# A change to a kernel

A Trainium2 kernel in Tile for eight cores. Each change is traced through the code before it is run; then its result is given, and at the end why.

## The inputs

From the reference program:

~~~python
D_MODEL = 1024
BATCH = 1
SEQ = 256
DEPTH = 2
GRID_W = 64
CTX_LEN = 256
F_GROUPS = 4
F_DIM = 64
F_WIDTH = F_GROUPS * F_DIM
A_HEADS = 4
A_DH = 64
A_DV = 2 * A_DH
A_QK_WIDTH = A_HEADS * 2 * A_DH
A_WIDTH = A_HEADS * A_DV
Q_BLOCK = 128
ROPE_BASE = 10000.0
G_GROUPS = 4
G_DIM = 64
G_WIDTH = G_GROUPS * G_DIM
CHUNK = 128
MIX_WIDTH = F_WIDTH + A_WIDTH + G_WIDTH
IN_COLS = F_WIDTH + 2 * A_QK_WIDTH + A_WIDTH + 2 * G_WIDTH
COL_SPLITS = [F_WIDTH, F_WIDTH + A_QK_WIDTH, F_WIDTH + 2 * A_QK_WIDTH, F_WIDTH + 2 * A_QK_WIDTH + A_WIDTH]
N_EXPERTS = 16
N_EXPERT_GROUPS = 4
EXPERTS_PER_GROUP = N_EXPERTS // N_EXPERT_GROUPS
TOP_K = 2
D_EXPERT = 512
LN_EPS = 1e-5
RMS_EPS = 1e-5
DEEPNORM_ALPHA = (2 * DEPTH) ** 0.25
DEEPNORM_BETA = (8 * DEPTH) ** -0.25
kernel_name = "hybrid_fourier_diffattn_sgu_moe_dit"
_drawn_inputs = setup_float32
def setup_float32(seed: int = 0) -> dict:
    key = jax.random.key(0)
    ks = jax.random.split(key, 22)
    D = D_MODEL
    f32 = jnp.float32
    def nrm(k, shape, scale):
        return jax.random.normal(k, shape, f32) * scale
    return {
        "x": nrm(ks[0], (BATCH, SEQ, D), 1.0),
        "c": nrm(ks[1], (BATCH, D), 1.0),
        "ctx": nrm(ks[2], (BATCH, CTX_LEN, D), 1.0),
        "c_ctx": nrm(ks[3], (D,), 1.0),
        "w_ada": nrm(ks[4], (DEPTH, D, 6 * D), 0.5 * D ** -0.5),
        "b_ada": nrm(ks[5], (DEPTH, 6 * D), 0.02),
        "w_in": nrm(ks[6], (DEPTH, D, IN_COLS), D ** -0.5),
        "w_fourier": nrm(ks[7], (DEPTH, F_GROUPS, F_DIM, F_DIM), F_DIM ** -0.5),
        "diff_lambda": nrm(ks[8], (DEPTH, 4, A_DH), 0.1),
        "diff_subln": 1.0 + nrm(ks[9], (DEPTH, A_DV), 0.02),
        "sgu_ln_g": 1.0 + nrm(ks[10], (DEPTH, G_WIDTH), 0.02),
        "sgu_ln_b": nrm(ks[11], (DEPTH, G_WIDTH), 0.02),
        "sgu_w": nrm(ks[12], (DEPTH, G_GROUPS, CHUNK, CHUNK), CHUNK ** -0.5),
        "sgu_b": 1.0 + nrm(ks[13], (DEPTH, G_GROUPS, CHUNK), 0.02),
        "w_out": nrm(ks[14], (DEPTH, MIX_WIDTH, D), DEEPNORM_BETA * MIX_WIDTH ** -0.5),
        "ln_g": 1.0 + nrm(ks[15], (DEPTH, 2, D), 0.02),
        "ln_b": nrm(ks[16], (DEPTH, 2, D), 0.02),
        "w_router": nrm(ks[17], (D, N_EXPERTS), D ** -0.5),
        "router_bias": nrm(ks[18], (N_EXPERTS,), 0.01),
        "moe_w1": nrm(ks[19], (DEPTH, N_EXPERTS, D, D_EXPERT), D ** -0.5),
        "moe_w3": nrm(ks[20], (DEPTH, N_EXPERTS, D, D_EXPERT), D ** -0.5),
        "moe_w2": nrm(ks[21], (DEPTH, N_EXPERTS, D_EXPERT, D), DEEPNORM_BETA * D_EXPERT ** -0.5),
    }
def setup_float32(seed=0):
    import zlib
    import numpy as np
    out = dict(_drawn_inputs(seed))
    spreads = {}
    factors = {'b_ada': 2.833,
     'diff_lambda': 8.0,
     'diff_subln': 25.701,
     'sgu_ln_g': 44.147,
     'sgu_ln_b': 36.405,
     'sgu_b': 38.259}
    for name, (base, spread) in spreads.items():
        noise = np.random.default_rng([zlib.crc32(name.encode()), seed]).standard_normal(out[name].shape)
        drawn = base * np.exp(spread * noise) if base else spread * noise
        out[name] = jnp.asarray(drawn.astype(out[name].dtype))
    for name, factor in factors.items():
        out[name] = (out[name] * factor).astype(out[name].dtype)
    return out
def setup_inputs():
    return {k: jnp.asarray(v).astype(jnp.bfloat16) for k, v in setup_float32(0).items()}
~~~

## The kernel

This version passes the check below. Parts that the changes do not touch are left out, as marked.

~~~python
import math
import numpy as np
import ml_dtypes
from concourse import mybir
import concourse.bass as bass
F32 = mybir.dt.float32
BF = mybir.dt.bfloat16
A = mybir.AluOpType
AF = mybir.ActivationFunctionType
X = mybir.AxisListType.X
GROUPS = [list(range(8))]
# ... lines 12 to 18 stand in the diff
        "w_ada": (None, None, SHARD),
        "b_ada": (None, SHARD),
# ... lines 21 to 24 left out
def _consts():
    bf = ml_dtypes.bfloat16
    ident = np.eye(128, dtype=np.float32)
# ... lines 28 to 51 left out
    cs = np.zeros((128, 2, 256), np.float32)
# ... lines 53 to 65 left out
    disp = np.zeros((128, 6, 128), np.float32)
    p = np.arange(128)
    for i, T in enumerate((64, 32)):
        same = (p[:, None] // T) == (p[None, :] // T)
# ... lines 70 to 73 left out
def kernel(tc, ins, outs):
    nc = tc.nc
    V, S, G, P = nc.vector, nc.scalar, nc.gpsimd, nc.tensor
# ... lines 77 to 81 left out
    pid = nc.partition_id()
# ... lines 83 to 86 left out
    cp = es.enter_context(tc.sbuf_pool(name="const", bufs=1))
# ... lines 88 to 90 left out
    sp = es.enter_context(tc.psum_pool(name="pss", bufs=1))
    tp = es.enter_context(tc.psum_pool(name="pst", bufs=2))
    def dma(out, in_, gate=None, q=None):
        d = (q or nc.sync).dma_start(out=out, in_=in_)
        if gate is not None:
            tc.add_manual_dep(d.ins, gate.ins.name,
# ... lines 97 to 99 left out
    def sdma(out, in_):
        return dma(out, in_, q=nc.scalar)
    def mm(out, lhsT, rhs, start, stop):
        return P.matmul(out, lhsT, rhs, start=start, stop=stop)
    def interleaved(items):
        o, w, r = items[0][:3]
        first = mm(o, w, r, True, False)
        with tc.issue_after(first.ins):
            for i, it in enumerate(items[1:]):
                mm(it[0], it[1], it[2], False, i == len(items) - 2)
    def bank(dt=F32):
        return pp.tile([128, 512], F32, name="bank")
    S.preload_act_table_set("natural_log_exp_and_others")
# ... lines 113 to 123 stand in the diff
        w = ins["w_ada"][l].rearrange("(a p) f -> p a f", p=128)
        for k in range(2):
            dma(t[:, k * 4:(k + 1) * 4], w[:, k * 4:(k + 1) * 4], gate)
        return t
    wada0 = ada_load(0)
    xr = ap.tile([128, 4, 1024], BF, name="xr", tag="b8", bufs=4)
    dma(xr[:, 0:2, :], ins["x"][0].rearrange("(c p) d -> p c d", p=128))
    dma(xr[:, 2:4, :], ins["ctx"][0].rearrange("(c p) d -> p c d", p=128))
    def win_load(l):
        t = wp.tile([128, 8, 832], BF, name="win")
        w = ins["w_in"][l].rearrange("(a p) f -> p a f", p=128)
        def keys(gate=None):
            dma(t[:, :, 192:320], w[:, :, bass.ds(768 + hh * 128, 128)], gate)
        def rest(gate=None):
            dma(t[:, :, 64:192], w[:, :, bass.ds(256 + hh * 128, 128)], gate)
            dma(t[:, :, 448:704], w[:, :, 2048:2304], gate)
            dma(t[:, :, 704:832], w[:, :, bass.ds(1792 + ss * 128, 128)], gate)
            dma(t[:, :, 320:448], w[:, :, bass.ds(1280 + hh * 128, 128)], gate)
            dma(t[:, :, 0:64], w[:, :, bass.ds(hh * 64, 64)], gate)
        return t, keys, rest
# ... lines 144 to 146 left out
    sdma(tab[:], tab_d[bass.ds(ss, 1), :, :].rearrange("o p f -> (o p) f"))
    cs = tab[:, 0:512].rearrange("p (k t) -> p k t", k=2)
    csq = tab[:, 512:768].rearrange("p (k t) -> p k t", k=2)
    def gdma(out, in_):
# ... lines 151 to 160 stand in the diff
        dma(ta[:], w[256:768, :].rearrange("(a p) f -> p a f", p=128), gate)
        ts = wp.tile([128, 2, 1024], BF, name="wos")
        dma(ts[:], w[768:1024, :].rearrange("(a p) f -> p a f", p=128), gate)
        tf = wp.tile([64, 4, 1024], BF, name="wof")
        dma(tf[:], w[0:256, :].rearrange("(a p) f -> p a f", p=64), gate)
        return ta, ts, tf
    def w1_load(l, e, gate):
        t = wp.tile([128, 8, 512], BF, name=f"w1_{e}")
        dma(t[:], ins["moe_w1"][l, e].rearrange("(a p) f -> p a f", p=128), gate)
        return t
    def w3_load(l, e, gate):
        t = wp.tile([128, 8, 512], BF, name=f"w3_{e}")
        dma(t[:], ins["moe_w3"][l, e].rearrange("(a p) f -> p a f", p=128), gate)
        return t
    def w2_load(l, e, gate):
        t = wp.tile([128, 4, 1024], BF, name=f"w2_{e}")
        dma(t[:], ins["moe_w2"][l, e].rearrange("(a p) f -> p a f", p=128), gate)
        return t
# ... lines 179 to 186 stand in the diff
    S.activation(cth[:], tps[:, 0:16], AF.Exp, scale=-1.0)
    V.tensor_scalar(cth[:], cth[:], 1.0, None, A.add)
# ... lines 189 to 205 stand in the diff
        interleaved([(ps[:, i * 2:i * 2 + 2], wada[:, k, i * 128:(i + 1) * 128], cact[:, :, k], k == 7)
                     for kh in range(2) for i in range(6) for k in range(kh * 4, kh * 4 + 4)])
        ms = ap.tile([128, 6, 2], F32, name=f"ms{l}")
        gate_ms[0] = V.tensor_tensor(ms[:], ps[:, 0:12].rearrange("p (i s) -> p i s", s=2),
# ... lines 210 to 222 left out
    dft = cp.tile([128, 2, 2, 128], BF, name="dft")
    dlr = cp.tile([128, 2, 4, 64], BF, name="dlr")
    wrb = cp.tile([128, 8, 16], BF, name="wrb")
    rbb = cp.tile([128, 16], BF, name="rbb")
# ... lines 227 to 232 stand in the diff
        late_dma(gln[:, :, 1, :], ins["sgu_ln_b"][:, bass.ds(ss * 128, 128)].unsqueeze(0).to_broadcast([128, 2, 128]))
        for gg in range(2):
            late_dma(bsb[gg * 64:(gg + 1) * 64, :, :],
# ... lines 236 to 260 stand in the diff
        s2 = ap.tile([128, 8, 2], F32, name=f"s2_{l}")
        V.tensor_scalar(s2[:], md[:, 4], 1.0, None, A.add)
        a2 = ap.tile([128, 8, 2], F32, name=f"a2_{l}")
        V.tensor_tensor(a2[:], s2[:], lng[:, l, 0, :].unsqueeze(2).to_broadcast([128, 8, 2]), A.mult)
        b2 = ap.tile([128, 8, 2], F32, name=f"b2_{l}")
        V.tensor_tensor(b2[:], s2[:], lnb[:, l, 0, :].unsqueeze(2).to_broadcast([128, 8, 2]), A.mult)
        V.tensor_tensor(b2[:], b2[:], md[:, 3], A.add)
        return s1, a2, b2
# ... lines 269 to 286 stand in the diff
    wrf = cp.tile([128, 8, 16], F32, name="wrf")
    rbf = cp.tile([128, 16], F32, name="rbf")
    def late_prep():
        dl2 = cp.tile([128, 2, 2, 64], F32, name="dl2")
        dlv = dlr[:].rearrange("p l (a b) d -> p l a b d", a=2)
        for l in range(2):
            V.tensor_tensor(dl2[:, l], dlv[:, l, :, 0, :], dlv[:, l, :, 1, :], A.mult)
        dls = cp.tile([128, 4], F32, name="dls")
        V.tensor_reduce(dls[:], dl2[:].rearrange("p l a d -> p (l a) d"), X, A.add)
        S.activation(dls[:], dls[:], AF.Exp)
        for l in range(2):
            li = 0.8 - 0.6 * math.exp(-0.3 * l)
            V.scalar_tensor_tensor(nlam[:, l:l + 1], dls[:, 2 * l + 1:2 * l + 2], -li, dls[:, 2 * l:2 * l + 1],
                                   A.add, A.subtract)
        G.tensor_copy(wrf[:], wrb[:])
        G.tensor_copy(rbf[:], rbb[:])
    def prep_l(l):
        ps = bank()
# ... lines 305 to 311 stand in the diff
    def a2a(dst, src):
        with tc.collective(replica_groups=GROUPS, shared_outs=[dst], sems=1) as c:
# ... lines 314 to 375 stand in the diff
                eb = ap.tile([128, 2, 512], BF, name=f"e{st}", tag=f"at{st}")
                ls = ap.tile([128, 2], F32, name=f"ls{st}")
                es = []
                for c in range(2):
                    sps = sp.tile([128, 512], F32, name="sps", bufs=2)
# ... lines 381 to 400 stand in the diff
            zps = zb = None
            for st, (nk, k0, ls, es) in enumerate(pieces):
                V.reciprocal(ls[:], ls[:])
# ... lines 404 to 413 left out
                if st == 0:
# ... lines 415 to 417 left out
                    for ci in range(2 * ns):
                        mm(zps[:, ci * 128:(ci + 1) * 128], fT[:, ci * 128:(ci + 1) * 128], ccw[:, l, :], True, True)
                    zb = ap.tile([128, 4, 128], BF, name="zb")
                    S.copy(zb[:, 0:2 * ns, :].rearrange("p a b -> p (a b)"), zps[:, 0:nf])
# ... lines 422 to 430 stand in the diff
                    mm(ops[:, st * 128:(st + 1) * 128], vb[:, o0 + kt, :], aT[:, kt, :], kt == 0, kt == n - 1)
            sq = ap.tile([128, 256], BF, name="osq")
            S.activation(sq[:, 0:nq], ops[:, 0:nq], AF.Square)
# ... lines 434 to 448 left out
            V.tensor_tensor(vnb[:], vn[:], gln[:, l, 1, :], A.add)
            mps = sp.tile([128, 512], F32, name="sps", bufs=2)
# ... lines 451 to 456 stand in the diff
            for st in range(ns):
                V.scalar_tensor_tensor(snd_a[:, :, st * 16:(st + 1) * 16],
                                       ops[:, st * 128:(st + 1) * 128].rearrange("p (r j) -> p r j", j=16),
# ... lines 460 to 472 left out
        return rcv_s, rcv_a
    def bcm(t, T):
# ... lines 475 to 481 stand in the diff
            S.activation(zz[:, hs, 1, :], z[:, hs], AF.Square)
            S.copy(zz[:, hs, 0, :], z[:, hs])
        ps = bank()
        for dt in range(8):
            mm(ps[:, 0:2 * T], on1024, zz[:, dt, :, :].rearrange("p a t -> p (a t)"), dt == 0, dt == 7)
        sq = ap.tile([128, T], F32, name="lsq", tag="lsq")
# ... lines 488 to 506 stand in the diff
            res_gate[0] = V.tensor_tensor(zh, mmps[:, hs].rearrange("p a (s t) -> p a s t", s=ns),
                                          g[:, hs, 0:ns].unsqueeze(3).to_broadcast([128, 4, ns, n]), A.mult)
# ... lines 509 to 515 stand in the diff
        ps = bank()
        o = ps[:, 0:8 * T].rearrange("p (a t) -> p a t", a=8)
        rcv_s, rcv_a = rcv
# ... lines 519 to 526 left out
        for m in range(8):
            mc = slice(m * 128, (m + 1) * 128)
            for g in range(4):
                items.append((o[:, m, :], wof[:, g, mc],
                              rcv_s[0:64, 2 * g:2 * g + 2, 16:16 + fa].rearrange("p c (s j) -> p s c j", j=16)))
            for q in range(2):
# ... lines 533 to 556 stand in the diff
        with tc.collective(replica_groups=GROUPS, shared_outs=[htok[:]], sems=1) as c:
# ... lines 558 to 566 stand in the diff
        V.reciprocal(sc[:], sc[:])
        sel = ap.tile([128, 16], F32, name="sel")
        V.tensor_tensor(sel[:], sc[:], rbf[:], A.add)
# ... lines 570 to 576 left out
        gs = ap.tile([128, 4], F32, name="gs")
        gs2 = ap.tile([128, 4], F32, name="gs2")
        V.tensor_tensor(gs[:], hv_[:, :, 0], hv_[:, :, 1], A.add)
        V.tensor_tensor(gs2[:], mv_[:, :, 0], mv_[:, :, 1], A.max)
# ... lines 581 to 588 stand in the diff
        V.max(t8[:], sel[:])
        mk = ap.tile([128, 16], BF, name="mk")
        V.tensor_scalar(mk[:], sel[:], t8[:, 1:2], None, A.is_ge)
        nmk = ap.tile([128, 16], F32, name="nmk")
        V.tensor_scalar(nmk[:], sel[:], t8[:, 1:2], 10000.0, A.is_lt, A.mult)
# ... lines 594 to 600 stand in the diff
        V.reciprocal(gm[:], gm[:])
        gsd = ap.tile([128, 8, 6], F32, name=f"gsd{l}", tag="gsd")
        V.tensor_scalar(gsd[:, :, 0:2], gsel[:].rearrange("p (d e) -> p d e", e=2), gm[:, 0:1], None, A.mult)
        V.tensor_tensor(gsd[:, :, 2:4], nmk[:].rearrange("p (d e) -> p d e", e=2),
# ... lines 605 to 612 stand in the diff
        per = 8 // nb
        iota = disp[:, 4:6, :].rearrange("p a b -> p (a b)")
        cap = 192 if ns == 2 else 128
        V.tensor_tensor(pads[0][:, 8:16, :], gr[:, 1:9, 4:6], gr[:, 0:8, 4:6], A.add)
        V.tensor_tensor(pads[1][:, 8:16, :], pads[0][:, 8:16, :], pads[0][:, 6:14, :], A.add)
        V.tensor_tensor(pads[2][:, 8:16, :], pads[1][:, 8:16, :], pads[1][:, 4:12, :], A.add)
        pos = ap.tile([128, 8, 2], F32, name="pos")
# ... lines 620 to 625 stand in the diff
            tail = C > 128
            nch = 3 if tail else 2
            if base:
                pk_ = ap.tile([128, 8, 2], F32, name="posk")
                V.tensor_scalar(pk_[:], pos[:], float(-base), None, A.add)
            else:
                pk_ = pos
# ... lines 633 to 643 stand in the diff
            i = 0
            for kk in range(per):
                pb = [bank() for _ in range(nb)]
# ... lines 647 to 653 left out
            at = ap.tile([128, 2, 4, C], BF, name="at", tag="at1")
# ... lines 655 to 660 left out
            def slots():
                gsp = sp.tile([128, 512], F32, name="sps", bufs=2)
                for c, ps_, e, sl in chunks:
                    for r in range(8):
# ... lines 665 to 671 stand in the diff
                                P.transpose(tps[ps_, r * T:(r + 1) * T], oh[0:T, r, e, sl], ident[0:T, 0:T],
                                            tile_position=(0, ps_.start))
                    S.copy(st_[:, c, :], tps[:, 0:N])
            for e in range(2):
                w1, w3, w2 = wts[e]
                for hm in range(2):
# ... lines 678 to 684 left out
                    th = ap.tile([128, 2 * C], F32, name="th", tag="th", bufs=2)
# ... lines 686 to 689 left out
                    V.tensor_tensor(th[:], th[:], p1[:, 0:2 * C], A.mult)
                    V.tensor_tensor(at[:, e, 2 * hm:2 * hm + 2, :].rearrange("p m s -> p (m s)"), th[:],
                                    p3[:, 0:2 * C], A.mult)
# ... lines 693 to 700 stand in the diff
                for d2 in range(2):
                    yp = bank()
# ... lines 703 to 712 left out
            for m in range(8):
# ... lines 714 to 718 left out
                if base:
                    V.tensor_tensor(dst, src, dst, A.add)
                elif m % 2:
                    V.tensor_copy(dst, src)
# ... lines 723 to 733 stand in the diff
        ps = bank()
        for hf in range(2):
# ... lines 736 to 738 left out
    grs = []
# ... lines 740 to 743 left out
    pads = []
# ... lines 745 to 750 left out
    for st in range(2):
        V.tensor_copy(qs[:, :, st, :], hT5[:, :, st, bass.ds(ss, 1), :].rearrange("p a o t -> p a (o t)"))
    gsx = ap.tile([128, 8, 128], BF, name="gsx", tag="zz")
    V.tensor_copy(gsx[:], hT[:, :, bass.ds(hh * 128, 128)])
    rcv = stage_a(0, win0, lambda dt, c0, n: hT[:, dt, c0 * 128:(c0 + n) * 128],
                  lambda dt: qs[:, dt, :, :].rearrange("p s t -> p (s t)"),
# ... lines 757 to 774 stand in the diff
        s1_1, a2_1, b2_1 = derive(1, md1)
        an = ap.tile([128, 8, 2], F32, name="an")
        bn = ap.tile([128, 8, 2], F32, name="bn")
        V.tensor_tensor(an[:], s1_1[:], lng[:, 0, 1, :].unsqueeze(2).to_broadcast([128, 8, 2]), A.mult)
# ... lines 779 to 801 stand in the diff
    c1 = hh % 2
# ... lines 803 to 809 stand in the diff
            return hag5[:, c0, dt, :, :]
# ... lines 811 to 828 stand in the diff
    fin = ap.tile([128, 8, 256], BF, name="fin", tag="b8", bufs=4)
# ... lines 830 to 836 left out
~~~

## The check

Each version is built for the chip and then run in the instruction-level simulator with its race detector on. The run must end, and the outputs must be finite and agree with the reference within bounds. A version can fail by a data race, a semaphore race, a deadlock, NaN or inf, wrong values, a read of memory that it has not written, or a refusal by the build. The simulator fills memory that was never written with NaN and refuses most reads of bytes that still belong to an earlier tile. Tile gives a tile its slot at its first write; tiles of one tag take their slots in the order in which the code first writes them, while other ready work may be reordered; a deadlock over slots is found when the kernel is built.

## Change 1, to the kernel above

~~~diff
--- before.py
+++ after.py
@@ -12,7 +12,6 @@
 ALPHA = 4.0 ** 0.25
 LN_EPS = 1e-5
 RMS_EPS = 1e-5
-OVERFLOW = False
 SHARD = ("core_a", "core_b", "hbm")
 def input_shard_spec():
     return {
@@ -113,11 +112,12 @@
     epsc = cp.tile([128, 1], F32, name="epsc")
     V.memset(epsc[:], LN_EPS)
     pk = cp.tile([128, 768], BF, name="pk")
-    crow = cp.tile([16, 128], BF, name="crow")
-    rows = cp.tile([80, 128], BF, name="rows")
+    crow = cp.tile([28, 128], BF, name="crow")
+    rows = cp.tile([66, 128], BF, name="rows")
     dma(crow[0:8, :], ins["c"][0, :].rearrange("(a p) -> a p", p=128))
     sdma(crow[8:16, :], ins["c_ctx"][:].rearrange("(a p) -> a p", p=128))
     sdma(pk[:], pack_d[:, :])
+    sdma(crow[16:28, :], ins["b_ada"][:, :].rearrange("l (a p) -> (l a) p", p=128))
     ident, rotT, on1024, on128, ones, cc = [pk[:, i * 128:(i + 1) * 128] for i in range(6)]
     def ada_load(l, gate=None):
         t = wp.tile([128, 8, 768], BF, name="wada")
@@ -151,10 +151,13 @@
         return dma(out, in_, q=nc.gpsimd)
     def late_dma(out, in_):
         return dma(out, in_, gate_ms[0])
-    gdma(rows[0:12, :], ins["b_ada"][:, :].rearrange("l (a p) -> (l a) p", p=128))
-    gdma(rows[12:44, :], ins["ln_g"][:, :, :].rearrange("l k (a p) -> (l k a) p", p=128))
-    gdma(rows[44:76, :], ins["ln_b"][:, :, :].rearrange("l k (a p) -> (l k a) p", p=128))
-    gdma(rows[76:78, :], ins["diff_subln"][:, :])
+    gdma(rows[0:32, :], ins["ln_g"][:, :, :].rearrange("l k (a p) -> (l k a) p", p=128))
+    gdma(rows[32:64, :], ins["ln_b"][:, :, :].rearrange("l k (a p) -> (l k a) p", p=128))
+    gdma(rows[64:66, :], ins["diff_subln"][:, :])
+    xor_ = cp.tile([64, 1024], BF, name="xor_")
+    for st, nm_ in enumerate(("x", "ctx")):
+        for c in range(2):
+            gdma(xor_[st * 32 + c * 16:st * 32 + (c + 1) * 16, :], ins[nm_][0, bass.ds(pid * 16 + c * 128, 16), :])
     def wout_load(l, gate):
         w = ins["w_out"][l]
         ta = wp.tile([128, 4, 1024], BF, name="woa")
@@ -179,8 +182,9 @@
     def rsqrt(out, in_, eps):
         S.activation(out, in_, AF.Ln, bias=eps)
         S.activation(out, out, AF.Exp, scale=-0.5)
-    tps = tp.tile([128, 512], BF, name="tps")
-    P.transpose(tps[:, 0:16], crow[:, :], ident[0:16, 0:16])
+    tps = tp.tile([128, 1024], BF, name="tps")
+    P.transpose(tps[:, 0:28], crow[:, :], ident[0:28, 0:28])
+    badaT = cp.tile([128, 12], F32, name="badaT")
     cT = cp.tile([128, 16], F32, name="cT")
     V.tensor_copy(cT[:], tps[:, 0:16])
     cth = cp.tile([128, 16], F32, name="cth")
@@ -189,17 +193,25 @@
     V.reciprocal(cth[:], cth[:])
     cact = cp.tile([128, 2, 8], BF, name="cact")
     V.tensor_tensor(cact[:].rearrange("p a b -> p (a b)"), cth[:], cT[:], A.mult)
-    tps = tp.tile([128, 512], BF, name="tps")
-    P.transpose(tps[:, 0:78], rows[0:78, :], ident[0:78, 0:78])
-    prm = cp.tile([128, 80], F32, name="prm")
-    V.tensor_copy(prm[:, 0:78], tps[:, 0:78])
-    bada = prm[:, 0:12].rearrange("p (l a) -> p l a", l=2)
-    lng = prm[:, 12:44].rearrange("p (l k a) -> p l k a", l=2, k=2)
-    lnb = prm[:, 44:76].rearrange("p (l k a) -> p l k a", l=2, k=2)
+    V.tensor_copy(badaT[:], tps[:, 16:28])
+    bada = badaT[:].rearrange("p (l a) -> p l a", l=2)
+    prm = cp.tile([128, 66], F32, name="prm")
+    lng = prm[:, 0:32].rearrange("p (l k a) -> p l k a", l=2, k=2)
+    lnb = prm[:, 32:64].rearrange("p (l k a) -> p l k a", l=2, k=2)
     subl = cp.tile([128, 2], F32, name="subl")
-    for l in range(2):
-        li = 0.8 - 0.6 * math.exp(-0.3 * l)
-        V.tensor_scalar(subl[:, l:l + 1], prm[:, 76 + l:77 + l], 1.0 - li, None, A.mult)
+    xown = ap.tile([128, 8, 64], F32, name="xown")
+    def params():
+        tps = tp.tile([128, 1024], BF, name="tps")
+        P.transpose(tps[:, 0:66], rows[0:66, :], ident[0:66, 0:66])
+        V.tensor_copy(prm[:], tps[:, 0:66])
+        for l in range(2):
+            li = 0.8 - 0.6 * math.exp(-0.3 * l)
+            V.tensor_scalar(subl[:, l:l + 1], prm[:, 64 + l:65 + l], 1.0 - li, None, A.mult)
+    def own_tokens():
+        tps = tp.tile([128, 1024], BF, name="tps")
+        for dt in range(8):
+            P.transpose(tps[:, dt * 64:(dt + 1) * 64], xor_[:, dt * 128:(dt + 1) * 128], ident[0:64, 0:64])
+        S.copy(xown[:].rearrange("p a t -> p (a t)"), tps[:, 0:512])
     gate_ms = [None]
     def mods(l, wada):
         ps = bank()
@@ -227,6 +239,8 @@
     disp = cp.tile([128, 6, 128], BF, name="disp")
     def late_loads():
         win0_rest(gate_ms[0])
+        late_dma(dlr[:].rearrange("p l k d -> p (l k d)"),
+             ins["diff_lambda"][:, :, :].rearrange("l k d -> (l k d)").unsqueeze(0).to_broadcast([128, 512]))
         for l in range(2):
             late_dma(wsr[:, l], ins["sgu_w"][l, bass.ds(ss * 2, 2), :, :].rearrange("g q p -> q g p"))
         late_dma(gln[:, :, 0, :], ins["sgu_ln_g"][:, bass.ds(ss * 128, 128)].unsqueeze(0).to_broadcast([128, 2, 128]))
@@ -236,25 +250,10 @@
                  ins["sgu_b"][:, bass.ds(ss * 2 + gg, 1), :].rearrange("l o q -> o l q").to_broadcast([64, 2, 128]))
         late_dma(wf[:], ins["w_fourier"][:, bass.ds(hh, 1), :, :].rearrange("l o c d -> (o c) l d"))
         late_dma(dft[:].rearrange("p k t n -> p (k t n)"), dft_d[bass.ds(ss, 1), :, :].rearrange("o p f -> (o p) f"))
-        late_dma(dlr[:].rearrange("p l k d -> p (l k d)"),
-             ins["diff_lambda"][:, :, :].rearrange("l k d -> (l k d)").unsqueeze(0).to_broadcast([128, 512]))
         late_dma(wrb[:], ins["w_router"][:, :].rearrange("(a p) e -> p a e", p=128))
         late_dma(rbb[:], ins["router_bias"][:].unsqueeze(0).to_broadcast([128, 16]))
         late_dma(disp[:].rearrange("p a b -> p (a b)"), disp_d[:, :])
     md0 = mods(0, wada0)
-    xT = ap.tile([128, 8, 512], BF, name="xT", tag="b8", bufs=4)
-    for dt in range(8):
-        tps = tp.tile([128, 512], BF, name="tps")
-        for sc in range(4):
-            P.transpose(tps[:, sc * 128:(sc + 1) * 128], xr[:, sc, dt * 128:(dt + 1) * 128], ident)
-        if dt % 2:
-            V.tensor_copy(xT[:, dt, :], tps[:])
-        else:
-            S.copy(xT[:, dt, :], tps[:])
-    xown = ap.tile([128, 8, 64], F32, name="xown")
-    G.tensor_copy(
-        xown[:].rearrange("p a (s j) -> p a s j", s=4),
-        xT[:].rearrange("p a (s t) -> p a s t", s=4)[:, :, :, bass.ds(pid * 16, 16)])
     def derive(l, md):
         s1 = ap.tile([128, 8, 2], F32, name=f"s1_{l}")
         V.tensor_scalar(s1[:], md[:, 1], 1.0, None, A.add)
@@ -269,18 +268,25 @@
     s1_0 = ap.tile([128, 8, 2], F32, name="s1x")
     gate_m = V.tensor_scalar(s1_0[:], md0[:, 1], 1.0, None, A.add)
     wout0 = wout_load(0, gate_m)
-    w1a, w3a = w1_load(0, 0, gate_m), w3_load(0, 0, gate_m)
+    wada1 = ada_load(1, gate_m)
     sh0 = md0[:, 0]
     hT = ap.tile([128, 8, 512], BF, name="hT", tag="b8", bufs=4)
-    for dt in range(8):
+    for dp in range(4):
+        tps = tp.tile([128, 1024], BF, name="tps")
         for st in range(2):
-            o, i = hT[:, dt, st * 256:(st + 1) * 256], xT[:, dt, st * 256:(st + 1) * 256]
-            if st == 1 and dt % 2 == 0:
-                S.activation(o, i, AF.Identity, bias=sh0[:, dt, st:st + 1], scale=s1_0[:, dt, st:st + 1])
-            else:
-                (G if dt in (5, 7) and st == 1 else V).tensor_scalar(
-                    o, i, s1_0[:, dt, st:st + 1], sh0[:, dt, st:st + 1], A.mult, A.add)
-    _, a2_0, b2_0 = derive(0, md0)
+            for d2 in range(2):
+                for c in range(2):
+                    P.transpose(tps[:, d2 * 512 + st * 256 + c * 128:d2 * 512 + st * 256 + (c + 1) * 128],
+                                xr[:, st * 2 + c, (dp * 2 + d2) * 128:(dp * 2 + d2 + 1) * 128], ident)
+        for d2 in range(2):
+            dt = dp * 2 + d2
+            for st in range(2):
+                o = hT[:, dt, st * 256:(st + 1) * 256]
+                i = tps[:, d2 * 512 + st * 256:d2 * 512 + (st + 1) * 256]
+                if st == 1:
+                    S.activation(o, i, AF.Identity, bias=sh0[:, dt, st:st + 1], scale=s1_0[:, dt, st:st + 1])
+                else:
+                    hlast = V.tensor_scalar(o, i, s1_0[:, dt, st:st + 1], sh0[:, dt, st:st + 1], A.mult, A.add)
     nlam = cp.tile([128, 2], F32, name="nlam")
     ccw = cp.tile([64, 2, 128], BF, name="ccw")
     wsT = cp.tile([128, 2, 2, 128], BF, name="wsT")
@@ -305,7 +311,7 @@
         for k in range(2):
             mm(ps[0:64, k * 64:(k + 1) * 64], cc[0:64, k * 64:(k + 1) * 64], wf[:, l, :], True, True)
         S.copy(ccw[:, l, :], ps[0:64, 0:128])
-        tps = tp.tile([128, 512], BF, name="tps")
+        tps = tp.tile([128, 1024], BF, name="tps")
         for gg in range(2):
             P.transpose(tps[:, gg * 128:(gg + 1) * 128], wsr[:, l, gg, :], ident)
         S.copy(wsT[:, l].rearrange("p g q -> p (g q)"), tps[:, 0:256])
@@ -314,62 +320,48 @@
             inc = c.remote_dma_broadcast_einops(dst, src, remote_sem=c.sems[0],
                                                 rearrange="R p S f -> S p R f")
             c.wait_inc(c.sems[0], inc, acquire=[dst])
+    def warm(rhs, n):
+        wps = sp.tile([128, 512], F32, name="sps", bufs=2)
+        for _ in range(n):
+            mm(wps[:, 0:rhs.shape[-1]], ident, rhs, True, True)
     def stage_a(l, win, hv, qsel, gsel, ns):
         fa = 16 * ns
         snd_a = ap.tile([128, 8, fa], BF, name=f"snda{l}", tag="snda")
         snd_s = ap.tile([128, 8, 16 + fa], BF, name=f"snds{l}", tag="snds")
         G.memset(snd_s[64:128, :, 16:16 + fa], 0.0)
         nq = 128 * ns
-        kps = bank()
-        for dt in range(8):
-            kmm = mm(kps[:], win[:, dt, 192:320], hv(dt, 0, 4), dt == 0, dt == 7)
-        kT = ap.tile([128, 512], BF, name="kT")
-        S.copy(kT[:], kps[:])
-        qps = bank()
-        for dt in range(8):
-            mm(qps[:, 0:nq], win[:, dt, 64:192], qsel(dt), dt == 0, dt == 7)
-        qT = ap.tile([128, 256], BF, name="qT")
-        qcp = S.activation(qT[:, 0:nq], qps[:, 0:nq], AF.Copy, scale=0.125)
-        gps = bank()
-        for dt in range(8):
-            mm(gps[:, 0:256], gsel(dt), win[:, dt, 448:704], dt == 0, dt == 7)
-        for dt in range(8):
-            mm(gps[:, 256:384], win[:, dt, 704:832], gsel(dt), dt == 0, dt == 7)
-        rps = bank()
-        mm(rps[:, 0:256], rotT, kT[:, 0:256], True, True)
-        mm(rps[:, 256:384], rotT, qT[:, 0:128], True, True)
-        t1 = ap.tile([128, 384], F32, name="rt1", tag="th", bufs=2)
-        t2 = ap.tile([128, 384], F32, name="rt2", tag="th", bufs=2)
-        V.tensor_tensor(t1[:, 0:256], kps[:, 0:256], cs[:, 0, :], A.mult)
-        V.tensor_tensor(t1[:, 256:384], qps[:, 0:128], csq[:, 0, :], A.mult)
-        V.tensor_tensor(t2[:, 0:256], rps[:, 0:256], cs[:, 1, :], A.mult)
-        V.tensor_tensor(t2[:, 256:384], rps[:, 256:384], csq[:, 1, :], A.mult)
-        V.tensor_tensor(kT[:, 0:256], t1[:, 0:256], t2[:, 0:256], A.add)
-        qadd = V.tensor_tensor(qT[:, 0:128], t1[:, 256:384], t2[:, 256:384], A.add)
-        vps = bank()
-        vb = ap.tile([128, 4, 128], BF, name="vb")
-        if l == 0:
-            for ci in range(4):
-                for dt in range(8):
-                    vmm = mm(vps[:, ci * 128:(ci + 1) * 128], hv(dt, ci, 1), win[:, dt, 320:448], dt == 0, dt == 7)
-            S.copy(vb[:].rearrange("p a b -> p (a b)"), vps[:])
-        else:
+        with tc.manual_schedule(engines={mybir.EngineType.PE}):
+            kps = bank()
             for dt in range(8):
-                mm(vps[:], win[:, dt, 320:448], hv(dt, 0, 4), dt == 0, dt == 7)
-            vT = ap.tile([128, 512], BF, name="vT")
-            S.copy(vT[:], vps[:])
-            tps = tp.tile([128, 512], BF, name="tps")
-            for ci in range(4):
-                P.transpose(tps[:, ci * 128:(ci + 1) * 128], vT[:, ci * 128:(ci + 1) * 128], ident)
-            V.tensor_copy(vb[:].rearrange("p a b -> p (a b)"), tps[:])
-        if l == 0:
-            with tc.issue_after(vmm.ins), tc.issue_after(qadd.ins), tc.issue_after(qcp.ins):
-                late_prep()
-                prep_l(0)
-        fps = bank()
-        nf = 256 * ns
-        with tc.manual_schedule(engines={mybir.EngineType.PE}):
+                mm(kps[:], win[:, dt, 192:320], hv(dt, 0, 4), dt == 0, dt == 7)
+            kT = ap.tile([128, 512], BF, name="kT")
+            S.copy(kT[:], kps[:])
+            qps = bank()
+            for dt in range(8):
+                mm(qps[:, 0:nq], win[:, dt, 64:192], qsel(dt), dt == 0, dt == 7)
+            qT = ap.tile([128, 256], BF, name="qT")
+            S.activation(qT[:, 0:nq], qps[:, 0:nq], AF.Copy, scale=0.125)
+            rps = sp.tile([128, 512], F32, name="sps", bufs=2)
+            rpq = sp.tile([128, 512], F32, name="sps", bufs=2)
+            mm(rps[:, 0:256], rotT, kT[:, 0:256], True, True)
+            gps = bank()
+            for dt in range(8):
+                mm(gps[:, 0:256], gsel(dt), win[:, dt, 448:704], dt == 0, dt == 7)
+            mm(rpq[:, 0:128], rotT, qT[:, 0:128], True, True)
+            for dt in range(8):
+                mm(gps[:, 256:384], win[:, dt, 704:832], gsel(dt), dt == 0, dt == 7)
+            t1 = ap.tile([128, 384], F32, name="rt1", tag="th", bufs=2)
+            t2 = ap.tile([128, 384], F32, name="rt2", tag="th", bufs=2)
+            V.tensor_tensor(t1[:, 0:256], kps[:, 0:256], cs[:, 0, :], A.mult)
+            V.tensor_tensor(t2[:, 0:256], rps[:, 0:256], cs[:, 1, :], A.mult)
+            V.tensor_tensor(kT[:, 0:256], t1[:, 0:256], t2[:, 0:256], A.add)
+            V.tensor_tensor(t1[:, 256:384], qps[:, 0:128], csq[:, 0, :], A.mult)
+            V.tensor_tensor(t2[:, 256:384], rpq[:, 0:128], csq[:, 1, :], A.mult)
+            V.tensor_tensor(qT[:, 0:128], t1[:, 256:384], t2[:, 256:384], A.add)
+            fps = bank()
+            nf = 256 * ns
             pieces = []
+            vb = ap.tile([128, 4, 128], BF, name="vb")
             for st in range(ns):
                 nk = 512 if st == 0 else 256
                 k0 = 0 if st == 0 else 256
@@ -381,20 +373,46 @@
                     mm(sps[:, 0:nk], qT[c * 64:(c + 1) * 64, st * 128:(st + 1) * 128],
                        kT[c * 64:(c + 1) * 64, k0:k0 + nk], True, True)
                     nm = ap.tile([128, 1], F32, name=f"nm{st}{c}")
-                    V.tensor_reduce(nm[:], sps[:, 0:nk], X, A.max, negate=True)
+                    red = V.tensor_reduce(nm[:], sps[:, 0:nk], X, A.max, negate=True)
                     e = eb[:, c, :]
-                    S.activation(e[:, 0:nk], sps[:, 0:nk], AF.Exp, bias=nm[:], accum_out=ls[:, c:c + 1])
+                    eact = S.activation(e[:, 0:nk], sps[:, 0:nk], AF.Exp, bias=nm[:], accum_out=ls[:, c:c + 1])
                     es.append(e)
                 pieces.append((nk, k0, ls, es))
                 if st == 0:
-                    for dt in range(8):
-                        mm(fps[0:64, 0:nf], win[:, dt, 0:64], hv(dt, 0, 2 * ns), dt == 0, dt == 7)
+                    vps = bank()
+                    if l == 0:
+                        for ci in range(4):
+                            for dt in range(8):
+                                mm(vps[:, ci * 128:(ci + 1) * 128], hv(dt, ci, 1), win[:, dt, 320:448],
+                                   dt == 0, dt == 7)
+                        S.copy(vb[:].rearrange("p a b -> p (a b)"), vps[:])
+                        with tc.issue_after(red.ins), tc.issue_after(eact.ins):
+                            late_prep()
+                    else:
+                        for dt in range(8):
+                            mm(vps[:], win[:, dt, 320:448], hv(dt, 0, 4), dt == 0, dt == 7)
+                        vT = ap.tile([128, 512], BF, name="vT")
+                        S.copy(vT[:], vps[:])
+            for dt in range(8):
+                mm(fps[0:64, 0:nf], win[:, dt, 0:64], hv(dt, 0, 2 * ns), dt == 0, dt == 7)
+            if l == 0:
+                with tc.issue_after(red.ins), tc.issue_after(eact.ins):
+                    prep_l(0)
+                    params()
+            else:
+                tps = tp.tile([128, 1024], BF, name="tps")
+                for ci in range(4):
+                    P.transpose(tps[:, ci * 128:(ci + 1) * 128], vT[:, ci * 128:(ci + 1) * 128], ident)
+                V.tensor_copy(vb[:].rearrange("p a b -> p (a b)"), tps[:, 0:512])
             g2 = ap.tile([128, 384], F32, name="g2", tag="hf")
             S.activation(g2[:], gps[:, 0:384], AF.Square)
             V.tensor_scalar(g2[:], g2[:], 0.044715, 1.0, A.mult, A.add)
             V.tensor_tensor(g2[:], g2[:], gps[:, 0:384], A.mult)
             S.activation(g2[:], g2[:], AF.Exp, scale=-1.5957691216057308)
             V.tensor_scalar(g2[:], g2[:], 1.0, 1e30, A.add, A.min)
+            S.activation(g2[:], g2[:], AF.Ln)
+            S.activation(g2[:], g2[:], AF.Exp, scale=-1.0)
+            V.tensor_tensor(g2[:], g2[:], gps[:, 0:384], A.mult)
             fT = ap.tile([64, 512], BF, name="fT")
             S.copy(fT[:, 0:nf], fps[0:64, 0:nf])
             aTs = []
@@ -422,9 +440,6 @@
                 else:
                     V.tensor_copy(aT[:, 0:2, :].rearrange("p a b -> p (a b)"), aps[:, 0:256])
                 aTs.append((aT, nk // 128, k0 // 128))
-            S.activation(g2[:], g2[:], AF.Ln)
-            S.activation(g2[:], g2[:], AF.Exp, scale=-1.0)
-            V.tensor_tensor(g2[:], g2[:], gps[:, 0:384], A.mult)
             ops = bank()
             for st, (aT, n, o0) in enumerate(aTs):
                 for kt in range(n):
@@ -451,6 +466,9 @@
             mm(mps[:, 0:nq], on128, sq[:, 0:nq], True, True)
             rst = ap.tile([128, 256], F32, name="orst")
             rsqrt(rst[:, 0:nq], mps[:, 0:nq], epsc[:, 0:1])
+            if l == 0:
+                own_tokens()
+            warm(aTs[0][0][:].rearrange("p a b -> p (a b)"), 6)
             xps = sp.tile([128, 512], F32, name="sps", bufs=2)
             for gg in range(2):
                 mm(xps[gg * 64:(gg + 1) * 64, 0:128], vnb[:, gg * 64:(gg + 1) * 64], wsT[:, l, gg, :], True, True)
@@ -475,7 +493,7 @@
         return t.unsqueeze(1).to_broadcast([128, 8, T])
     def bct(t, T):
         return t.unsqueeze(2).to_broadcast([128, 8, T])
-    def layernorm(z, T, nm):
+    def layernorm(z, T, ns, a, b, out, out_v=None):
         zz = ap.tile([128, 8, 2, T], BF, name="zz", tag="zz")
         for hf in range(2):
             hs = slice(hf * 4, hf * 4 + 4)
@@ -488,19 +506,25 @@
         V.tensor_copy(sq[:], ps[:, 0:T])
         V.tensor_tensor(sq[:], sq[:], sq[:], A.mult)
         V.tensor_tensor(sq[:], ps[:, T:2 * T], sq[:], A.subtract)
-        rsqrt(sq[:], sq[:], epsc[:, 0:1])
-        V.tensor_tensor(z[:], z[:], bcm(ps[:, 0:T], T), A.subtract)
-        V.tensor_tensor(z[:], z[:], bcm(sq[:], T), A.mult)
-    def affine_st(out, xn, a, b, T, ns, eng, tmp):
         n = T // ns
         v = lambda t: t.rearrange("p a (s t) -> p a s t", s=ns)
         c = lambda t: t[:, :, 0:ns].unsqueeze(3).to_broadcast([128, 8, ns, n])
-        eng.tensor_tensor(v(tmp[:]), v(xn[:]), c(a), A.mult)
-        eng.tensor_tensor(v(out[:]), v(tmp[:]), c(b), A.add)
+        V.tensor_tensor(z[:], z[:], bcm(ps[:, 0:T], T), A.subtract)
+        rsqrt(sq[:], sq[:], epsc[:, 0:1])
+        tmp = ap.tile([128, 8, T], F32, name="tmpv", tag="tmpv")
+        V.tensor_tensor(v(tmp[:]), v(z[:]), c(a), A.mult)
+        V.tensor_tensor(tmp[:], tmp[:], bcm(sq[:], T), A.mult)
+        V.tensor_tensor(out, v(tmp[:]) if out_v is None else out_v(tmp), c(b) if out_v is None else b, A.add)
+        return sq
+    def carry(z, rstd, x, l, k, T):
+        tg = ap.tile([128, 8, T], F32, name="tmpg", tag="tmpg")
+        G.tensor_tensor(tg[:], z[:, :, 0:T], bcm(rstd[:, 0:T], T), A.mult)
+        G.tensor_tensor(tg[:], tg[:], bct(lng[:, l, k, :], T), A.mult)
+        G.tensor_tensor(x[:], tg[:], bct(lnb[:, l, k, :], T), A.add)
     res_gate = [None]
     def resid(mmps, g, xo, T, ns, nm):
         n = T // ns
-        z = ap.tile([128, 8, T], F32, name="z", tag="qz")
+        z = ap.tile([128, 8, T], F32, name="z", tag="zt")
         for hf in range(2):
             hs = slice(hf * 4, hf * 4 + 4)
             zh = z[:, hs].rearrange("p a (s t) -> p a s t", s=ns)
@@ -509,7 +533,7 @@
             V.scalar_tensor_tensor(z[:, hs].rearrange("p a t -> p (a t)"), xo[:, hs].rearrange("p a t -> p (a t)"),
                                    ALPHA, z[:, hs].rearrange("p a t -> p (a t)"), A.mult, A.add)
         return z
-    def stage_b(l, rcv, wout, xo, md, a2, b2, ns, after_mix):
+    def stage_b(l, rcv, wout, xo, md, a2, b2, ns, after_mix, hook=None):
         woa, wos, wof = wout
         T = 32 * ns
         fa = 16 * ns
@@ -533,24 +557,24 @@
                 items.append((o[:, m, :], wos[:, q, mc], rcv_s[:, q:2 * (2 * ns):2, 0:16]))
         interleaved(items)
         z = resid(o, md[:, 2], xo, T, ns, "b")
-        layernorm(z, T, "b")
-        tmp = ap.tile([128, 8, T], F32, name="tmpv", tag="tmpv")
         hf = ap.tile([128, 8, T], F32, name="hf", tag="hf")
-        affine_st(hf, z, a2, b2, T, ns, V, tmp)
+        rstd = layernorm(z, T, ns, a2, b2, hf[:].rearrange("p a (s t) -> p a s t", s=ns))
+        if l == 0:
+            hook()
         nb = 128 // T
         per = 8 // nb
         W = per * 128
         hb = ap.tile([128, 8, T], BF, name=f"hb{l}", tag="hb")
         S.copy(hb[:, 0:4], hf[:, 0:4])
         S.copy(hb[:, 4:8], hf[:, 4:8])
+        tps = tp.tile([128, 1024], BF, name="tps")
+        for dt in range(8):
+            b, k = dt // per, dt % per
+            P.transpose(tps[b * T:(b + 1) * T, k * 128:(k + 1) * 128], hb[:, dt, :], ident, tile_position=(0, b * T))
         lps = bank()
         for dt in range(8):
             for b in range(nb):
                 mm(lps[b * T:(b + 1) * T, 0:16], hf[:, dt, :], wrf[:, dt, :], dt == 0, dt == 7)
-        tps = tp.tile([128, 512], BF, name="tps")
-        for dt in range(8):
-            b, k = dt // per, dt % per
-            P.transpose(tps[b * T:(b + 1) * T, k * 128:(k + 1) * 128], hb[:, dt, :], ident, tile_position=(0, b * T))
         hts = ap.tile([128, W], BF, name=f"hts{l}", tag="hts")
         S.copy(hts[:], tps[:, 0:W])
         htok = ap.tile([128, 8, W], BF, name=f"htok{l}", tag="b8", bufs=4)
@@ -558,9 +582,8 @@
             inc = c.remote_dma_broadcast_einops(htok[:], hts[:], remote_sem=c.sems[0], repeat="R p f -> S p R f")
             c.wait_inc(c.sems[0], inc, acquire=[htok[:]])
         x1 = ap.tile([128, 8, T], F32, name=f"x1_{l}", tag="x1_")
-        tg = ap.tile([128, 8, T], F32, name="tmpg", tag="tmpg")
-        G.tensor_tensor(tg[:], z[:], bct(lng[:, l, 0, :], T), A.mult)
-        G.tensor_tensor(x1[:], tg[:], bct(lnb[:, l, 0, :], T), A.add)
+        def fin_x1():
+            carry(z, rstd, x1, l, 0, T)
         sc = ap.tile([128, 16], F32, name="sc")
         S.activation(sc[:], lps[:, 0:16], AF.Exp, scale=-1.0)
         V.tensor_scalar(sc[:], sc[:], 1.0, None, A.add)
@@ -581,8 +604,7 @@
         V.tensor_tensor(gs[:], gs[:], gs2[:], A.max)
         gm = ap.tile([128, 1], F32, name="gm")
         V.tensor_reduce(gm[:], gs[:], X, A.max)
-        V.tensor_scalar(gs[:], gs[:], gm[:, 0:1], 1.0, A.is_ge, A.subtract)
-        V.tensor_scalar(gs[:], gs[:], 1e30, None, A.mult)
+        V.tensor_scalar(gs[:], gs[:], gm[:, 0:1], -1e30, A.is_lt, A.mult)
         V.tensor_tensor(sel[:].rearrange("t (g b) -> t g b", b=4), sel[:].rearrange("t (g b) -> t g b", b=4),
                         gs[:].unsqueeze(2).to_broadcast([128, 4, 4]), A.add)
         t8 = ap.tile([128, 8], F32, name="t8")
@@ -594,7 +616,9 @@
         pps = bank()
         ci = 2 * (2 - ns)
         mm(pps[:, 0:16], disp[:, ci, :], mk[:], True, True)
-        mm(pps[:, 16:32], disp[:, ci + 1, :], mk[:], True, True)
+        lastp = mm(pps[:, 16:32], disp[:, ci + 1, :], mk[:], True, True)
+        with tc.issue_after(lastp.ins):
+            warm(hts[:], 9 if l == 0 else 14)
         gsel = ap.tile([128, 16], F32, name="gsel")
         V.tensor_tensor(gsel[:], mk[:], sc[:], A.mult)
         V.tensor_reduce(gm[:], gsel[:], X, A.add)
@@ -605,8 +629,8 @@
                         pps[:, 0:16].rearrange("p (d e) -> p d e", e=2), A.add)
         V.tensor_copy(gsd[:, :, 4:6], pps[:, 16:32].rearrange("p (d e) -> p d e", e=2))
         a2a(grs[l][:, 1:9, :], gsd[:])
-        return htok, x1, grs[l]
-    def stage_c(l, htok, gr, wts, ns, mid=None):
+        return htok, x1, grs[l], fin_x1
+    def stage_c(l, htok, gr, wts, ns, fin_x1):
         T = 32 * ns
         N = 8 * T
         nb = 128 // T
@@ -620,6 +644,9 @@
         V.tensor_tensor(pos[:], gr[:, 1:9, 2:4], pads[2][:, 7:15, :], A.add)
         cmx = ap.tile([128, 1], F32, name="cmx")
         cnt = ap.tile([128, 1], mybir.dt.int32, name="cnt")
+        V.tensor_reduce(cmx[:], pads[2][:, 15, :], X, A.max)
+        V.tensor_copy(cnt[:], cmx[:])
+        n_slots = nc.values_load(cnt[0:1, 0:1], min_val=0, max_val=512)
         ghl = ap.tile([128, 8, 2, 2], BF, name="ghl")
         ysn = ap.tile([128, 2, 8, 4 * T], BF, name=f"ysn{l}", tag="b8", bufs=4)
         def one_pass(base, C):
@@ -633,11 +660,13 @@
             oh = ap.tile([128, 8, 2, C], BF, name="oh", tag="qz")
             for r in range(8):
                 for e in range(2):
-                    eng = G if (r % 4 == 3 and e == 1) else V
-                    eng.tensor_scalar(oh[:, r, e, :], iota[:, 0:C], pk_[:, r, e:e + 1], None, A.is_equal)
+                    onp = r % 4 == 3 and e == 1
+                    ohi = (G if onp else V).tensor_scalar(oh[:, r, e, :], iota[:, 0:C], pk_[:, r, e:e + 1], None,
+                                                          A.is_equal)
+                    lastg = ohi if onp else (lastg if r or e else None)
             if not base:
-                V.tensor_reduce(cmx[:], pads[2][:, 15, :], X, A.max)
-                V.tensor_copy(cnt[:], cmx[:])
+                with tc.issue_after(lastg.ins):
+                    fin_x1()
                 V.tensor_copy(ghl[:, :, :, 0], gr[:, 1:9, 0:2])
                 V.tensor_tensor(ghl[:, :, :, 1], gr[:, 1:9, 0:2], ghl[:, :, :, 0], A.subtract)
             hs = ap.tile([128, 8, 2 * C], BF, name="hs", tag="hs")
@@ -665,7 +694,7 @@
                         mm(gsp[ps_, 2 * c:2 * c + 2], oh[0:T, r, e, sl], ghl[0:T, r, e, :], r == 0, r == 7)
                 V.tensor_reduce(gsl[:], gsp[:, 0:2 * nch].rearrange("p (e h) -> p e h", h=2), X, A.add)
                 for c in range(nch):
-                    tps = tp.tile([128, 512], BF, name="tps")
+                    tps = tp.tile([128, 1024], BF, name="tps")
                     for c2, ps_, e, sl in chunks:
                         if c2 == c:
                             for r in range(8):
@@ -693,8 +722,6 @@
                 if not base and e == 0:
                     with tc.issue_after(pmm.ins):
                         slots()
-                        if mid is not None:
-                            mid()
             if base:
                 slots()
             for c in range(nch):
@@ -723,11 +750,9 @@
                 else:
                     S.copy(dst, src)
         one_pass(0, cap)
-        if OVERFLOW:
-            n = nc.values_load(cnt[0:1, 0:1], min_val=0, max_val=512)
-            with tc.If(n > cap):
-                for base in range(cap, N, 128):
-                    one_pass(base, 128)
+        with tc.If(n_slots > cap):
+            for base in range(cap, N, 128):
+                one_pass(base, 128)
         yrc = ap.tile([128, 2, 8, 4 * T], BF, name=f"yrc{l}", tag="b8", bufs=4)
         for hf in range(2):
             a2a(yrc[:, hf], ysn[:, hf])
@@ -757,18 +782,8 @@
                   lambda dt: gsx[:, dt, :], 2)
     nxt = {}
     def after_mix0(g):
-        nxt["w1"], nxt["w3"] = w1_load(0, 1, g), w3_load(0, 1, g)
-        nxt["w2"] = w2_load(0, 0, g)
+        nxt["w"] = [[w1_load(0, e, g), w3_load(0, e, g)] for e in range(2)]
         prep_l(1)
-    hall, x1, grc = stage_b(0, rcv, wout0, xown, md0, a2_0, b2_0, 2, after_mix0)
-    gg0 = cp.tile([128, 1], F32, name="gg0")
-    gate_g = V.tensor_copy(gg0[:], grc[:, 1, 0:1])
-    moe0 = [[w1a, w3a, nxt["w2"]], [nxt["w1"], nxt["w3"], w2_load(0, 1, gate_g)]]
-    wada1 = ada_load(1, gate_g)
-    win1, kk, rr = win_load(1)
-    kk(gate_g)
-    rr(gate_g)
-    wout1 = wout_load(1, gate_g)
     mid = {}
     def mid0():
         md1 = mods(1, wada1)
@@ -779,23 +794,28 @@
         V.tensor_tensor(bn[:], s1_1[:], lnb[:, 0, 1, :].unsqueeze(2).to_broadcast([128, 8, 2]), A.mult)
         V.tensor_tensor(bn[:], bn[:], md1[:, 0], A.add)
         mid.update(md1=md1, a2=a2_1, b2=b2_1, an=an, bn=bn)
-    ys = stage_c(0, hall, grc, moe0, 2, mid0)
+    _, a2_0, b2_0 = derive(0, md0)
+    htok, x1, grc, fin_x1 = stage_b(0, rcv, wout0, xown, md0, a2_0, b2_0, 2, after_mix0, mid0)
+    gg0 = cp.tile([128, 1], F32, name="gg0")
+    gate_g = V.tensor_copy(gg0[:], grc[:, 1, 0:1])
+    moe0 = [nxt["w"][e] + [w2_load(0, e, gate_g)] for e in range(2)]
+    win1, kk, rr = win_load(1)
+    kk(gate_g)
+    rr(gate_g)
+    wout1 = wout_load(1, gate_g)
+    moe1 = [[w1_load(1, e, gate_g), w3_load(1, e, gate_g)] for e in range(2)]
+    ys = stage_c(0, htok, grc, moe0, 2, fin_x1)
     md1, a2_1, b2_1, an, bn = [mid[k] for k in ("md1", "a2", "b2", "an", "bn")]
     z = resid(ys, md0[:, 5], x1, 64, 2, "c")
-    w1n = [w1_load(1, e, res_gate[0]) for e in range(2)]
-    layernorm(z, 64, "c")
     hb = ap.tile([128, 8, 64], BF, name="hbn", tag="hb")
-    tmp = ap.tile([128, 8, 64], F32, name="tmpv", tag="tmpv")
-    affine_st(hb, z, an, bn, 64, 2, V, tmp)
+    rstd = layernorm(z, 64, 2, an, bn, hb[:].rearrange("p a (s t) -> p a s t", s=2))
+    warm(hb[:].rearrange("p a t -> p (a t)"), 6)
     hag = ap.tile([128, 8, 512], BF, name="hag", tag="b8", bufs=4)
     with tc.collective(replica_groups=GROUPS, shared_outs=[hag[:]], sems=1) as c:
         inc = c.remote_dma_broadcast_einops(hag[:], hb[:].rearrange("p a t -> p (a t)"),
                                             remote_sem=c.sems[0], repeat="R p f -> S p R f")
         c.wait_inc(c.sems[0], inc, acquire=[hag[:]])
     x2 = ap.tile([128, 8, 32], F32, name="x2")
-    tg = ap.tile([128, 8, 32], F32, name="tg32", tag="tmpg")
-    G.tensor_tensor(tg[:], z[:, :, 0:32], bct(lng[:, 0, 1, :], 32), A.mult)
-    G.tensor_tensor(x2[:], tg[:], bct(lnb[:, 0, 1, :], 32), A.add)
     hag5 = hag[:].rearrange("p r (a s j) -> p s a r j", a=8, s=4)
     qs1 = ap.tile([128, 8, 8, 16], BF, name="qs1", tag="qz")
     gs1 = ap.tile([128, 8, 8, 16], BF, name="gs1", tag="zz")
@@ -803,7 +823,9 @@
     hag4 = hag[:].rearrange("p r (a s) -> p r a s", a=8)
     hag_a = hag[:].rearrange("p r (a s) -> p a r s", a=8)
     g1 = V.tensor_copy(qs1[:], hag_a[:, :, :, bass.ds(ss * 16, 16)])
-    moe1 = [[w1n[e], w3_load(1, e, g1), w2_load(1, e, g1)] for e in range(2)]
+    for e in range(2):
+        moe1[e].append(w2_load(1, e, g1))
+    carry(z, rstd, x2, 0, 1, 32)
     V.tensor_copy(gs1[:], hag_a[:, :, :, bass.ds(c1 * 16, 16)])
     def hv1(dt, c0, n):
         if n == 1:
@@ -811,18 +833,15 @@
         return hag5[:, c0:c0 + n, dt, :, :]
     rcv = stage_a(1, win1, hv1, lambda dt: qs1[:, dt, :, :].rearrange("p r j -> p (r j)"),
                   lambda dt: gs1[:, dt, :, :].rearrange("p r j -> p (r j)"), 1)
-    hall, x1, grc = stage_b(1, rcv, wout1, x2, md1, a2_1, b2_1, 1, lambda g: None)
-    ys = stage_c(1, hall, grc, moe1, 1)
+    htok, x1, grc, fin_x1 = stage_b(1, rcv, wout1, x2, md1, a2_1, b2_1, 1, lambda g: None)
+    ys = stage_c(1, htok, grc, moe1, 1, fin_x1)
     z = resid(ys, md1[:, 5], x1, 32, 1, "d")
-    layernorm(z, 32, "d")
-    t32 = ap.tile([128, 8, 32], F32, name="t32", tag="tmpv")
-    V.tensor_tensor(t32[:], z[:], bct(lng[:, 1, 1, :], 32), A.mult)
     xo = ap.tile([128, 2, 32, 4], BF, name="xo")
-    V.tensor_tensor(xo[:].rearrange("p h t q -> p q h t"), t32[:].rearrange("p (q h) t -> p q h t", h=2),
-                    lnb[:, 1, 1, :].rearrange("p (q h) -> p q h", h=2).unsqueeze(3).to_broadcast([128, 4, 2, 32]),
-                    A.add)
+    layernorm(z, 32, 1, lng[:, 1, 1, :].unsqueeze(2),
+              lnb[:, 1, 1, :].rearrange("p (q h) -> p q h", h=2).unsqueeze(3).to_broadcast([128, 4, 2, 32]),
+              xo[:].rearrange("p h t q -> p q h t"), lambda t: t[:].rearrange("p (q h) t -> p q h t", h=2))
     fo = ap.tile([128, 256], BF, name="fo")
-    tps = tp.tile([128, 512], BF, name="tps")
+    tps = tp.tile([128, 1024], BF, name="tps")
     for d in range(2):
         P.transpose(tps[:, d * 128:(d + 1) * 128], xo[:, d].rearrange("p t q -> p (t q)"), ident)
     V.tensor_copy(fo[:], tps[:, 0:256])
~~~

### Trace

1. Hunks in the diff's order.
 - `OVERFLOW` removed.
 - `crow` 16 to 28 rows and `rows` 80 to 66; `b_ada` moves to `crow`.
 - `xor_` is new, [64,1024], filled by four gpsimd DMAs.
 - `tps` becomes [128,1024] BF; `badaT`, `params()` and `own_tokens()` are new.
 - The `diff_lambda` load moves up. `xT` goes; `hT` is made from PSUM.
 - `wada1` loads earlier; layer-0 `w1_0`, `w3_0` load later.
 - `warm` writes an `sps` tile. `stage_a` comes under manual PE order, with `rps`, `rpq` on `sps`.
 - `layernorm` absorbs the affine step; `carry` is new; `z` moves from tag `qz` to `zt`.
 - `stage_b` gains `hook` and returns `fin_x1`; the group mask is rewritten.
 - `stage_c` loads `n_slots` and always has the `tc.If`.
 - Layer-1 `w1`, `w3` loads are traced before `stage_c(0)`.
 - The tail uses the new `layernorm`.

2. Parameter rows. `crow` holds c in 0:8, c_ctx in 8:16 and b_ada in 16:28: 2 layers times 768/128 = 6 makes 12 rows. `tps[:, 0:28]` is read as 0:16 for `cT` and 16:28 for `badaT`. `rows` holds 32 + 32 + 2 = 66, and `prm` is sliced 0:32, 32:64, 64 + l. Transposed widths 28 and 66 are even, so two-byte transposes pair into whole words as the Trainium skill's PSUM page requires. All indices agree.

3. Are `lng`, `lnb` or `subl` read before `params()`? It runs in `stage_a` at l == 0, after the score loop. `subl` feeds the later `snd_a` operation. `derive(0, md0)` now stands after `stage_a(0)`, and `derive(1, md1)` runs in the hook of `stage_b`. No printed read precedes the write.

4. `xown`. Rows `st * 32 + c * 16` hold tokens `pid * 16 + c * 128` of x or ctx. The removed code took `xT[:, :, s, pid*16 + j]` with s = 2·st + c, placed at s·16 + j: the same order. Eight transposes of 64 columns fill 512 columns, and `S.copy` takes 0:512. `own_tokens()` precedes `resid`, which reads `xo`.

5. `hT`. For dp = 0, d2 = 1, st = 1, c = 1 the output begins at 512 + 256 + 128 = 896 and ends at 1024. That is 2048 bytes, one bank. The source is `xr` chunk 3, dt = 1. The last trip takes dt = 7. ScalarE and VectorE both read this bank, and the Trainium skill's PSUM page calls even two reads a collision. Within one tensor Tile orders pairs of different engines on a bank, so these reads are serialized. BF reads from PSUM by either engine are legal.

6. PSUM slots in `stage_a`. `rps`, `rpq` fill the two `sps` slots. The first score needs the slot of `rps`, freed by `V.tensor_tensor(t2[:, 0:256], rps...)`; the second needs `rpq`, freed by the qT rotation. Neither VectorE read depends on a later PE instruction. Bank order is kps, qps, gps, vps, fps, then prep. Layer 1 asks for four banks at once through `pb` with nb = 4, so at least four exist. With four, fps takes kps, released by t1; prep takes qps, released likewise; in layer 1 zps can take vps, released by the copy to `vT`. `gps` has one accumulation group finished before the next starts, and rpq writes another bank.

7. `issue_after` in `stage_a`. `late_prep` follows `red`, `eact` of st = 0, c = 1; prep and params follow those of the last piece. PE order puts all scores before the prep matmuls. `red` and `eact` need only scores, so no edge points backwards.

8. `warm`. `aTs[0][0]` is 4 × 128 = 512 columns with nk = 512; `hts` has W = 512, then 256; `hb` has 8 × 64 = 512. Each output fits one bank and uses start. Nothing reads it, so the slot is free after the last matmul. In `stage_a` the order is mps, wps, xps; xps can take the slot of mps, freed by `rsqrt`, or that of wps. The inputs are written earlier.

9. Longer-lived `z`. `fin_x1` reads `z` after `oh` (tag `qz`) is first written. Would `oh` wait for `z`? `z` now has tag `zt`, and its next holder comes in the `resid` after `stage_c`, after `fin_x1`. The same holds for `rstd` (tag `lsq`). `x2` reads the second `z` before `stage_b(1)` writes a new one. `fin_x1` is traced for base 0 only, and `lastg` is set at r = 7, e = 1, a GpSimd operation. This closes.

10. LayerNorm algebra: ((z − mean)·a)·rstd + b equals the former result. `carry` uses centred `z`, times rstd, lng, plus lnb. For the tail `a` is [128,8,1], broadcast to [128,8,1,32]; `out_v` gives [128,4,2,32] as `xo` and b have. The PSUM mean is the sole PSUM input of its subtraction. The mask `is_lt` times −1e30 gives 0 or −1e30, as before.

11. The overflow branch. `cmx` and `cnt` are written before `values_load`. Passes start at 192, 320, 448 for N = 512, and 128 for N = 256; all slots are covered. `pk_` is rebuilt, `slots()` is called, and `dst` was written by pass 0. `ghl` is written in the base-0 pass.

12. Layer-1 `w1_e`, `w3_e` are first written, in code order, before layer 0's readers, some inside the `tc.If`. Weight tiles with one slot each total 13312 + 12288 + 8192 + 4096 + 8192 + 49152 = 95232 bytes. Two each give 190464, and the four `b8` slots add 32768: 223232, above about 212,800. So a uniform two-slot pool does not fit; the pool line is left out. With one slot the layer-1 DMA waits for release after the branch. Does layer 0 need anything behind it? `w2_load(0, e, gate_g)`, `win1` and `wout1` are traced first, and the printed `stage_c` lines show no weight DMA. Readers inside the branch run on compute engines. Tile may take other ready work, the branch as a unit included, ahead of an unready DMA. No cycle is shown, though a boundary that kept every earlier instruction before the branch would make one; this remains a risk.

13. `wada1` has `gate_m`, after md0, so `wada0` is already consumed when its slot is needed. The hook reads `wada1` in `stage_b`. `nxt["w"]` gets w1, w3; w2 is appended for both layers before `stage_c` unpacks three.

14. Weighing. Values, writers and shapes agree, and the printed PSUM slots release forwards. The riskiest new access is the early layer-1 expert load into a slot whose old readers reach into `tc.If(n_slots > cap)`; it closes if the load is ordered after that unit, as slot allocation at first write allows. The forecast is a pass, with a slot deadlock at build as the main alternative.

Verdict before the run: it passes the check (chance of passing: 70 in 100).

### Result

The version passed the check.

## Why change 1 passed

A near version deadlocked:

~~~text
concourse.bass_interp.DeadlockException: Deadlock detected!
Tile oh_942 (needed by I-950, InstTensorScalarPtr from kernel.py::664) is waiting for a slot of tag 'qz' of pool 'act' (bufs=1); all of that tag's slots are held by z_702.
Tile w1_0_909 (needed by I-910, InstDMACopy from kernel.py::93) is waiting for a slot of tag 'w1_0' (without tag= or offset=, a tile's tag is its name) of pool 'wts' (bufs=1); all of that tag's slots are held by w1_0_606.
Tile w3_0_911 (needed by I-912, InstDMACopy from kernel.py::93) is waiting for a slot of tag 'w3_0' (without tag= or offset=, a tile's tag is its name) of pool 'wts' (bufs=1); all of that tag's slots are held by w3_0_608.
[cut]
~~~

From that version to this one:

~~~diff
--- before.py
+++ after.py
@@ -525,5 +525,5 @@
     def resid(mmps, g, xo, T, ns, nm):
         n = T // ns
-        z = ap.tile([128, 8, T], F32, name="z", tag="qz")
+        z = ap.tile([128, 8, T], F32, name="z", tag="zt")
         for hf in range(2):
             hs = slice(hf * 4, hf * 4 + 4)
~~~

The easiest place to break was the slot of `z`. In `stage_c`, `fin_x1()` runs under `with tc.issue_after(lastg.ins):`. Its `carry` consists of three GpSimd operations, the first reading `z`. `lastg` ends as the GpSimd one-hot at r = 7, e = 1, which writes `oh`. So `z` can be released only after `oh` has been written, and `oh` has `tag="qz"`.

With `z` on `qz` too, the order closes on itself: `oh` waits for the slot of `z`, the release of `z` waits for `carry`, and `carry` is ordered behind a write of `oh`. The message names exactly the first wait: `oh_942` waits for tag `qz`, `bufs=1`, held by `z_702`. The printed lines supply the other two edges. `tag="zt"` in `resid` removes the first edge, and the next `zt` holder comes only after `fin_x1()`.

The waits of `w1_0_909` and `w3_0_911` are likely consequences: layer 0's expert matmuls come after `oh` and never release the old tiles.

The rule is that a slot's next tile waits for every accessor of its holder, so an order edge from the new tile's writer to the old tile's reader is a cycle. The message shows the wait and the code shows the order edge; that a release waits for every accessor is Tile's own rule.

On a chip. No chip run of this version is shown, and a pass in the simulator leaves that open.

The trace in hindsight. The forecast was right. Step 9 decided it: it asked whether `oh` would wait for `z` and closed that with tag `zt`. It did not spell out that `tc.issue_after(lastg.ins)` makes the old tag a certain cycle, and step 14 ranked the expert loads as the riskiest place instead.

The message settles step 12's open slot count: `w1_0` and `w3_0` have `bufs=1` in pool `wts`. The pass settles that the early layer-1 loads do not deadlock around `tc.If(n_slots > cap)`. The near version's waits on those tags likely follow from the `qz` stall.

Step 3's use of `subl` and step 6's slot for `zps` rested on left-out lines.

To carry over. When a change moves a tile's last reader behind an order edge such as `tc.issue_after`, check whether the instruction it follows writes a later tile on the same one-slot tag as the tile being read; if so, and if the order edge is to stay, the two tiles need different tags or a second slot.
